# A change to a kernel

A Trainium2 kernel in raw Bass. Each change is traced through the code before it is run; then its result is given, and at the end why.

## The inputs

From the reference program:

~~~python
D_MODEL = 1024
BATCH = 1
SEQ = 256
DEPTH = 1
N_HEADS = 8
HEAD_DIM = 64
ATTN_WIDTH = N_HEADS * HEAD_DIM
MOBA_BLOCK = 256
MOBA_TOPK = 3
Q_CHUNK = 64
NUM_BUCKETS = 32
MAX_DISTANCE = 128
POOL_WINDOWS = (2, 4, 8, 16)
POOL_GROUPS = 4
POOL_GROUP_DIM = 128
POOL_WIDTH = POOL_GROUPS * POOL_GROUP_DIM
N_BRANCHES = 2
IN_COLS = 3 * ATTN_WIDTH + POOL_WIDTH + N_BRANCHES * D_MODEL
N_EXPERTS = 32
TOP_K = 4
D_EXPERT = D_MODEL
SWIGLU_LIMIT = 7.0
SWIGLU_ALPHA = 1.702
EXPERT_BLOCK = 128
PLE_DIM = 256
RMS_EPS = 1e-6
kernel_name = "hybrid_moba_pool_moe_block"
_drawn_inputs = setup_inputs
def setup_inputs(seed: int = 0) -> dict:
    key = jax.random.key(seed)
    ks = jax.random.split(key, 24)
    def nrm(k, shape, scale):
        return jax.random.normal(k, shape, jnp.float32) * scale
    D, E, F = D_MODEL, N_EXPERTS, D_EXPERT
    return {
        "x": nrm(ks[0], (BATCH, SEQ, D), 1.0),
        "p": nrm(ks[1], (DEPTH, BATCH, SEQ, PLE_DIM), 1.0),
        "rel_bias": nrm(ks[2], (NUM_BUCKETS, N_HEADS), 0.5),
        "norm_mix_g": 1.0 + nrm(ks[3], (DEPTH, D), 0.05),
        "w_in": nrm(ks[4], (DEPTH, D, IN_COLS), D ** -0.5),
        "pool_w": nrm(ks[5], (DEPTH, POOL_GROUPS, POOL_GROUP_DIM, POOL_GROUP_DIM), POOL_GROUP_DIM ** -0.5),
        "pool_scale": 1.0 + nrm(ks[6], (DEPTH, POOL_WIDTH), 0.1),
        "w_o_attn": nrm(ks[7], (DEPTH, ATTN_WIDTH, D), ATTN_WIDTH ** -0.5),
        "w_o_pool": nrm(ks[8], (DEPTH, POOL_WIDTH, D), POOL_WIDTH ** -0.5),
        "w_out": nrm(ks[9], (DEPTH, D, D), D ** -0.5),
        "norm_ffn_g": 1.0 + nrm(ks[10], (DEPTH, D), 0.05),
        "router_w": nrm(ks[11], (DEPTH, D, E), D ** -0.5),
        "router_b": nrm(ks[12], (DEPTH, E), 0.01),
        "w_gate_up": nrm(ks[13], (DEPTH, E, D, 2 * F), D ** -0.5),
        "b_gate_up": nrm(ks[14], (DEPTH, E, 2 * F), 0.02),
        "w_down": nrm(ks[15], (DEPTH, E, F, D), F ** -0.5),
        "b_down": nrm(ks[16], (DEPTH, E, D), 0.02),
        "norm_ple_g": 1.0 + nrm(ks[17], (DEPTH, D), 0.05),
        "w_ple_gate": nrm(ks[18], (DEPTH, D, D), D ** -0.5),
        "w_ple_proj": nrm(ks[19], (DEPTH, PLE_DIM, D), PLE_DIM ** -0.5),
        "norm_final_g": 1.0 + nrm(ks[20], (D,), 0.05),
    }
def setup_inputs(seed=0):
    import zlib
    import numpy as np
    out = dict(_drawn_inputs(seed))
    spreads = {}
    factors = {'router_b': 2.729, 'b_gate_up': 6.04, 'b_down': 6.945, 'norm_ple_g': 7.255}
    for name, (base, spread) in spreads.items():
        noise = np.random.default_rng([zlib.crc32(name.encode()), seed]).standard_normal(out[name].shape)
        drawn = base * np.exp(spread * noise) if base else spread * noise
        out[name] = __import__('jax').numpy.asarray(drawn.astype(out[name].dtype))
    for name, factor in factors.items():
        out[name] = (out[name] * factor).astype(out[name].dtype)
    return out
~~~

## The kernel

This version passes the check below. Parts that the changes do not touch are left out, as marked.

~~~python
import math
from contextlib import ExitStack
import numpy as np
import concourse.bass as bass
from concourse import mybir
P = 128
D = 1024
T = 256
TB = T // P
KD = D // P
HEADS = 8
DH = 64
AW = HEADS * DH
NW = 2 * D
BUCKETS = 32
MAX_DISTANCE = 128
WINDOWS = (2, 4, 8, 16)
GROUPS = len(WINDOWS)
E = 32
TOP_K = 4
SLOTS = 64
N_EXTRA = 16
LIMIT = 7.0
ALPHA = 1.702
PLE = 256
EPS = 1e-6
NEG = -3.0e38
BANK = 512
BLOCK = NW // KD
BLOCKS = (0, 1, 2, 3, 6, 7, 4, 5) + tuple(range(8, 16))
N_IN = len(BLOCKS)
UNSPLIT = 2
RAW, HI = 4, 3
PLACES = [(u % RAW, RAW + u % HI) for u in range(N_IN)] + [(7, 11), (8, 5), (9, 6), (10, 0)] \
    + [(1, 12), (2, 11), (3, 7), (4, 8)]
U_O, U_OUT = N_IN, N_IN + 4
C_MIX, C_FFN, C_PLE, C_POOL, C_RW, C_BGU = 0, 8, 16, 24, 28, 28 + KD * E
N_PACK = C_BGU + E * 16
ALU = mybir.AluOpType
ACT = mybir.ActivationFunctionType
AX = mybir.AxisListType.X
# ... lines 42 to 46 left out
    def __init__(self, eng, sem):
        self.eng, self.sem, self.n = eng, sem, 0
    def __call__(self, ins):
        ins.then_inc(self.sem, 1)
        self.n = self.n + 1
        self.eng.wait_ge(self.sem, self.n)
def wait_pos(eng, sem, value):
    if not isinstance(value, int) or value > 0:
        eng.wait_ge(sem, value)
def block_kernel(nc, x, x_t, p_t, pack, rel_bias, bucket_of, w_in, pool_w, w_o_attn, w_o_pool, w_out,
                 router_b, w_gate_up, w_down, b_down, w_ple_gate, w_ple_proj, norm_final_g, out):
    ctx = ExitStack()
    with ctx:
        def sb(name, shape, dt=F32):
            return ctx.enter_context(nc.sbuf_tensor(name, shape, dt))
        def sem(name):
            return ctx.enter_context(nc.semaphore(name))
        bias_rows = nc.dram_tensor("bias_rows", (HEADS, P, 384), F32).ap()
        def sb_split(name, *shape):
            at = (nc.sbuf_base + 31) // 32 * 32
            return sb(name, [P, *shape]), [
                nc.alloc_sbuf_tensor_at(f"{name}_split{i}", [P, NW], F32R, offset=at + 4 * NW * i)
                for i in range(math.prod(shape) // NW)]
        ring, ring_split = sb_split("ring", 20, NW)
# ... lines 71 to 126 left out
        lt_sb = pick[:, :, :, :].rearrange("p h b s -> p h (b s)")
        g_act, l_act, sg, hid = (mid[:, i * BANK:(i + 1) * BANK] for i in range(4))
        bd_half = (y_sb[0:E, :], hid[0:E, :])
        wpg = ring[:, 16:20, :].rearrange("p s (j n) -> p (s j) n", j=2)
        wpp = ring[:, 4, :].rearrange("p (j n) -> p j n", j=2)
        pt_sb = ring[:, 5, 0:512].rearrange("p (j t) -> p j t", j=2)
        fg_bc = ring[:, 5, 1024:2048]
        pproj = ring[:, 6, :].rearrange("p (b n) -> p b n", b=TB)
        gate_s = ring[:, 7, :].rearrange("p (b n) -> p b n", b=TB)
        hp_t = mid[:, :].rearrange("p (c b t) -> p c b t", c=KD, b=TB)
        def stat(a, n=1):
            return small[:, a:a + n]
        ps = ctx.enter_context(nc.psum_tensor("ps", [P, 8 * BANK], F32))
        def bank(b, n=1):
            return ps[:, b * BANK:(b + n) * BANK]
        s_xt = [sem(f"xt_landed{i}") for i in range(2)]
        s_norms, s_pack, s_pw, s_x, s_relb, s_rb, s_bd = (sem(n) for n in (
# ... lines 144 to 151 left out
        s_dn = [sem(f"down_landed{u}") for u in range(4)]
        s_dn_last = [sem(f"late_down_landed{u}") for u in range(4)]
        s_ple_proj, s_fg = sem("ple_proj_landed"), sem("final_g_landed")
        s_out = sem("out_stored")
        consts_made, eps_ready = sem("consts_made"), sem("eps_ready")
# ... lines 157 to 162 left out
        h_hi_ready, h_lo_ready = sem("h_hi_ready"), sem("h_lo_ready")
        unit_used, hi_ready, lo_ready = sem("w_in_unit_used"), sem("weight_hi_ready"), sem("weight_lo_ready")
        part_hi, last_lo_ready = sem("merged_hi_ready"), sem("last_weight_lo_ready")
        merged_full = sem("merged_full")
# ... lines 167 to 191 left out
        pickg_ready, selt_done, sel_ready = sem("pick_g_ready"), sem("sel_turned"), sem("sel_ready")
        gu_used, gu_out, gut_done, gut_read = (sem(n) for n in (
            "gu_used", "gu_evacuated", "gu_turned", "gu_turned_read"))
        glu_ready, sig_ready, hid_ready = sem("glu_ready"), sem("sigmoid_ready"), sem("hid_ready")
        dn_used, y_ready, scat_done, added = (sem(n) for n in ("down_used", "y_ready", "scatter_done", "added"))
        pproj_done, pproj_out = sem("ple_proj_done"), sem("ple_proj_evacuated")
        fin_sq, fin_sum, fin_sqrt, fin_rstd = (sem(n) for n in (
            "final_squares", "final_sum", "final_sqrt", "final_rstd"))
# ... lines 200 to 203 left out
        def two_chunks(w, u):
            return w[2 * u * P:(2 * u + 2) * P, :].rearrange("(j p) n -> p j n", p=P)
        def slot2(s):
            return ring[:, s, :].rearrange("p (j n) -> p j n", j=2)
        def landed(eng, u):
            if u < U_O:
                eng.wait_ge(s_win[u % RAW], 16 * (u // RAW + 1))
            elif u < U_OUT:
                eng.wait_ge(s_wo[(u - U_O) // 2], 32)
            else:
                eng.wait_ge(s_wout[(u - U_OUT) // 2], 32)
        def split_in(u):
            return u - UNSPLIT + 1
        def hi_of(u):
            return ring_split[PLACES[u][1]][:, :]
        def lo_of(u):
            return ring_split[PLACES[u][0]][:, :]
        @block.sync
        def _(sp):
            def load_gu(e, h, k, landed):
                src = w_gate_up[e] if isinstance(e, int) else w_gate_up[bass.ds(e, 1)].rearrange("o d f -> (o d) f")
                sp.dma_start(ring[:, 8 * h + k, :], src[k * P:(k + 1) * P, :]).then_inc(landed, 16)
            def load_down(e, u, landed):
                src = w_down[e] if isinstance(e, int) else w_down[bass.ds(e, 1)].rearrange("o d f -> (o d) f")
                sp.dma_start(slot2(16 + u), two_chunks(src, u)).then_inc(landed, 16)
# ... lines 229 to 234 left out
            def load_in(u):
                if u >= RAW:
                    sp.wait_ge(unit_used, u - RAW + 1)
                sp.dma_start(ring[:, PLACES[u][0], :], w_in[BLOCKS[u]]).then_inc(s_win[u % RAW], 16)
# ... lines 239 to 252 left out
            for u in range(6, N_IN):
                load_in(u)
                if u >= N_IN - 4:
                    i = u - (N_IN - 4)
                    sp.dma_start(slot2(PLACES[U_O + i][0]), two_chunks(*wo_units[i])).then_inc(s_wo[i // 2], 16)
            for i in range(4):
                sp.wait_ge(unit_used, min(N_IN - 2 + i, N_IN))
# ... lines 260 to 288 left out
            for half in range(2):
                sp.dma_start(bd_half[half], b_down[:, half * BANK:(half + 1) * BANK]).then_inc(s_bd, 16)
            def next_gu(e, h, chunks=range(KD)):
                for k in chunks:
                    sp.wait_ge(gu_used, (e - 2) * KD + k + 1)
                    load_gu(e, h, k, s_gu[h][k])
            def next_down(e):
                for u in range(4):
                    sp.wait_ge(dn_used, (e - 1) * 4 + u + 1)
                    load_down(e, u, s_dn[u])
            GU_FIRST = 2
            def next_both(e, h):
                next_gu(e, h, range(GU_FIRST))
                next_down(e - 2)
                next_gu(e, h, range(GU_FIRST, KD))
            next_gu(2, 0)
            next_gu(3, 1)
            next_down(1)
            with sp.Fori(2, E // 2 - 1) as it:
                for h in range(2):
                    next_gu(2 * it + h, h)
                    next_down(2 * it + h - 2)
            for h in range(2):
                next_both(E - 2 + h, h)
            sp.wait_ge(gu_used, (E - 1) * KD)
            next_down(E - 2)
            for u in range(4):
                sp.dma_start(slot2(u), two_chunks(w_down[E - 1], u)).then_inc(s_dn_last[u], 16)
            sp.dma_start(pt_sb, p_t.rearrange("(j p) t -> p j t", p=P)).then_inc(s_ple_proj, 16)
            sp.dma_start(wpp, w_ple_proj.rearrange("(j p) n -> p j n", p=P)).then_inc(s_ple_proj, 16)
            for u in range(4):
                sp.wait_ge(dn_used, (E - 2) * 4 + u + 1)
                sp.dma_start(slot2(16 + u), two_chunks(w_ple_gate, u)).then_inc(s_dn[u], 16)
            sp.dma_start(fg_bc, norm_final_g.partition_broadcast(P)).then_inc(s_fg, 16)
            sp.wait_ge(lists_ready, 1)
            n_extra = sp.value_load(lists[0:1, 2 * N_EXTRA:2 * N_EXTRA + 1], min_val=0, max_val=N_EXTRA)
            with sp.If(n_extra > 0):
                with sp.Fori(0, n_extra) as i:
                    e = sp.value_load(lists[0:1, bass.ds(i, 1)], min_val=0, max_val=E - 1)
                    sp.wait_ge(gu_used, (i + E) * KD)
                    for k in range(KD):
                        load_gu(e, 1, k, s_gu[1][k])
                    sp.wait_ge(dn_used, (i + E) * 4)
                    for u in range(4):
                        src = w_down[bass.ds(e, 1)].rearrange("o d f -> (o d) f")
                        sp.dma_start(slot2(u), two_chunks(src, u)).then_inc(s_dn_last[u], 16)
            for b in range(TB):
                sp.wait_ge(fin_ready, 2 * b + 2)
                sp.dma_start(out[b * P:(b + 1) * P, :], gate_s[:, b, :]).then_inc(s_out, 16)
            sp.wait_ge(s_out, 32)
        @block.gpsimd
        def _(pool):
# ... lines 341 to 369 left out
            for u in (U_OUT + 2, U_OUT + 3):
                pool.wait_ge(hi_ready, split_in(u))
                pool.tensor_tensor(lo_of(u), ring[:, PLACES[u][0], :], hi_of(u).bitcast(F32),
                                   ALU.subtract).then_inc(last_lo_ready, 1)
        @block.scalar
        def _(act):
# ... lines 376 to 389 left out
            act.activation(h_hi, h_t, ACT.Copy).then_inc(h_hi_ready, 1)
            def hi(u):
                landed(act, u)
                if u < U_O:
                    wait_pos(act, unit_used, u - HI + 1)
                elif u < U_OUT:
                    wait_pos(act, unit_used, (0, 14, 15, 13)[u - U_O])
                elif u == U_OUT:
                    act.wait_ge(pv_done, 2)
                else:
                    act.wait_ge(po_done, 4)
                act.activation(hi_of(u), ring[:, PLACES[u][0], :], ACT.Copy).then_inc(hi_ready, 1)
            act.wait_ge(sumsq_done, 1)
            act.wait_ge(eps_ready, 1)
            act.activation(row256[:, :], bank(4)[:, 0:T], ACT.Sqrt, bias=stat(0), scale=1.0 / D).then_inc(rms_sqrt, 1)
            act.wait_ge(bias_mm, 1)
            act.wait_ge(consts_made, 2)
            act.activation(bias_v[:, 0:256], bank(5)[0:HEADS, 0:256], ACT.Copy).then_inc(bias_copied, 1)
            for u in range(UNSPLIT, 10):
                hi(u)
            act.wait_ge(unit_used, 8)
            act.wait_ge(col_ready, 1)
            for b in range(TB):
                act.activation(v_n[:, b, :], bank(4 + b), ACT.Copy, scale=stat(2 + b)).then_inc(v_out, 1)
            def g_sigmoid(i):
                act.wait_ge(g_scaled, i + 1)
                g2 = g_t[:, 2 * i:2 * i + 2, :].rearrange("p c t -> p (c t)")
                act.activation(g2, g2, ACT.Sigmoid).then_inc(g_out, 1)
            hi(10)
            for i in range(8):
                g_sigmoid(i)
                if i < 7:
                    hi(11 + i)
                if i == 4:
                    act.wait_ge(max_ready, 1)
                    for h in range(HEADS):
                        act.activation(prob1[:, h, :], prob1[:, h, :], ACT.Exp, bias=stat(40 + h),
                                       accum_out=stat(56 + h)).then_inc(exp_done, 1)
                    act.wait_ge(max_ready, 2)
                    for h in range(HEADS):
                        act.activation(prob0[:, h, :], prob0[:, h, :], ACT.Exp, bias=stat(48 + h),
                                       accum_out=stat(64 + h)).then_inc(exp_done, 1)
            for i in (8, 9):
                act.wait_ge(pooled_done, i - 7)
                for j in range(2):
                    g = 2 * (i - 8) + j
                    last = act.activation(pool2_hi[:, g, :], bank(6 + i % 2)[:, j * T:(j + 1) * T], ACT.Copy,
                                          scale=consts[:, C_POOL + g:C_POOL + g + 1])
                last.then_inc(g_out, 1)
            for i in range(0, 6, 2):
                act.wait_ge(probt_done, i + 1)
                act.activation(prob_t[:, 4 * i:4 * i + 4, :].rearrange("p j q -> p (j q)"), bank(i),
                               ACT.Copy).then_inc(probt_out, 1)
            hi(U_O + 2)
            act.wait_ge(probt_done, 6)
            for i in range(2):
                act.wait_ge(pv_done, i + 1)
                act.activation(attn_hi[:, 2 * i:2 * i + 2, :].rearrange("p c t -> p (c t)"), bank(6 + i),
                               ACT.Copy).then_inc(attn_hi_out, 1)
            for u in range(U_O + 3, U_OUT + 4):
                hi(u)
            for jj in range(4):
                act.wait_ge(merged_full, jj + 1)
                act.activation(merged_hi[:, 2 * jj:2 * jj + 2, :].rearrange("p c t -> p (c t)"),
                               mid[:, jj * BANK:(jj + 1) * BANK], ACT.Copy).then_inc(part_hi, 1)
            def squares(b, cols, at):
                act.activation(xg[:, :, :, :].rearrange("p a c s -> p (a c s)")[:, cols], acc[:, b, cols], ACT.Square,
                               accum_out=stat(at)).then_inc(sq_ready, 1)
            def root(b, of, bias):
                act.activation(stat(10 + b), stat(of), ACT.Sqrt, bias=stat(bias), scale=1.0 / D).then_inc(sqrt_ready, 1)
            def normed(b):
                act.wait_ge(rstd_ready, b + 1)
                act.activation(hfn[:, b, :], acc[:, b, :], ACT.Copy, scale=stat(12 + b)).then_inc(norm_ready, 1)
            def logits_evac(b):
                act.wait_ge(logits_mm, b + 1)
                act.activation(lt_sb[:, b, :], bank(b)[:, 0:P], ACT.Copy).then_inc(logits_out, 1)
            for n in range(2):
                for b in range(TB):
                    act.wait_ge(x1_ready, 2 * n + b + 1)
                    if n + b:
                        act.wait_ge(sq_ready, 2 * n + b)
                    squares(b, slice(n * BANK, (n + 1) * BANK), 8 + b if n else (1, 4)[b])
                    if n:
                        act.wait_ge(sq_ready, 3 + b)
# ... lines 474 to 484 left out
            def sigmoid_glu(n):
                act.wait_ge(glu_ready, n + 1)
                act.activation(sg, g_act, ACT.Sigmoid, scale=ALPHA).then_inc(sig_ready, 1)
            def evac_gu(n):
                act.wait_ge(gu_used, n * KD + KD)
                wait_pos(act, gut_done, n)
                act.activation(gu_sb[:, :], bank(0, 2), ACT.Copy).then_inc(gu_out, 1)
            def evac_sel(n):
                act.wait_ge(selt_done, n + 1)
                act.wait_ge(scat_done, 2 * n + 2)
                act.activation(sel[:, :], bank(4)[:, 0:T], ACT.Copy).then_inc(sel_ready, 1)
            def evac_y(n):
                act.wait_ge(dn_used, n * 4 + 4)
                wait_pos(act, scat_done, 2 * n + 2)
                act.activation(y_sb[:, :], bank(7), ACT.Copy).then_inc(y_ready, 1)
            def evac_gathered(n):
                act.wait_ge(gath_done, n + 1)
                wait_pos(act, xt_done, n)
                act.activation(spare[:, :], bank(6), ACT.Copy).then_inc(xn_ready, 1)
            def act_step(e):
                sigmoid_glu(e - 1)
                evac_gu(e)
                evac_gathered(e + 1)
                evac_sel(e - 1)
                evac_y(e - 1)
            act.wait_ge(gates_ready, 1)
            evac_gathered(0)
            act.wait_ge(gates_turned, 1)
            act.activation(gate_rows, bank(5)[0:E, 0:T], ACT.Copy).then_inc(gate_rows_ready, 1)
            evac_gu(0)
            act.wait_ge(lists_ready, 1)
            evac_gathered(1)
            act_step(1)
            with act.Fori(2, E - 1) as e:
                act_step(e)
            sigmoid_glu(E - 2)
            evac_gu(E - 1)
            evac_sel(E - 2)
            evac_y(E - 2)
            sigmoid_glu(E - 1)
            evac_y(E - 1)
            evac_sel(E - 1)
            def evac_ple_proj(i):
                act.wait_ge(pproj_done, i + 1)
                act.activation(pproj[:, i // 2, i % 2 * BANK:(i % 2 + 1) * BANK], bank(i), ACT.Copy).then_inc(pproj_out, 1)
            evac_ple_proj(0)
            act.wait_ge(lists_ready, 1)
            n_extra = act.value_load(lists[0:1, 2 * N_EXTRA:2 * N_EXTRA + 1], min_val=0, max_val=N_EXTRA)
            with act.If(n_extra > 0):
                with act.Fori(0, n_extra) as i:
                    n = i + E
                    evac_gathered(n)
                    evac_sel(n)
                    evac_gu(n)
                    sigmoid_glu(n)
                    evac_y(n)
            evac_ple_proj(1)
            evac_ple_proj(2)
            for b in range(TB):
                act.wait_ge(x2_ready, b + 1)
                act.wait_ge(sq_ready, 4 + b)
                squares(b, slice(0, D), 8 + b)
                if b == 0:
                    evac_ple_proj(3)
            for b in range(TB):
                act.wait_ge(sq_ready, 5 + b)
                root(b, 8 + b, 0)
            for b in range(TB):
                act.wait_ge(rstd_ready, 3 + b)
                for n in range(2):
                    act.wait_ge(gate_done, 2 * b + n + 1)
                    act.activation(gate_s[:, b, n * BANK:(n + 1) * BANK], bank(2 * b + n), ACT.Sigmoid,
                                   scale=stat(12 + b)).then_inc(gate_out, 1)
                act.activation(stat(60 + b), stat(0), ACT.Sqrt)
                for n in range(2):
                    act.wait_ge(x3_ready, 2 * b + n + 1)
                    act.activation(hfn[:, b, n * BANK:(n + 1) * BANK], acc[:, b, n * BANK:(n + 1) * BANK], ACT.Square,
                                   accum_out=stat(16 + 2 * b + n)).then_inc(fin_sq, 1)
                act.wait_ge(fin_sum, b + 1)
                act.activation(stat(72 + b), stat(74 + b), ACT.Sqrt, bias=stat(0), scale=1.0 / D).then_inc(fin_sqrt, 1)
                if b == 0:
                    act.activation(stat(62), stat(0), ACT.Sigmoid)
                act.wait_ge(fin_rstd, b + 1)
                act.activation(gate_s[:, b, BANK:D], gate_s[:, b, BANK:D], ACT.Copy,
                               scale=stat(76 + b)).then_inc(fin_ready, 1)
        @block.tensor
        def _(pe):
            def mm(o, l, r, start, stop, **kw):
                return pe.matmul(o, l, r, start=start, stop=stop, **kw)
            pe.wait_ge(consts_made, 2)
            def three(o, w_hi, w_lo, x_hi, x_lo, start, stop, act_first=False):
                for i, (w, x) in enumerate(((w_hi, x_hi), (w_hi, x_lo), (w_lo, x_hi))):
                    l, r = (x, w) if act_first else (w, x)
                    last = mm(o, l, r, start and i == 0, stop and i == 2)
                return last
            for k in range(KD):
# ... lines 581 to 584 left out
                for j in range(2):
                    last = mm(ps[:, j * T:(j + 1) * T], ring[:, 0, k * BLOCK + j * P:k * BLOCK + (j + 1) * P],
                              h_t[:, k, :], k == 0 and j == 0, k == KD - 1, skip_group_check=True)
            last.then_inc(unit_used, 1)
            pe.wait_ge(squares_added, 1)
            mm(bank(4)[:, 0:T], ones[:, :], x_ss, True, True).then_inc(sumsq_done, 1)
            pe.wait_ge(s_relb, 32)
            mm(bank(5)[0:HEADS, 0:T], relb[:, :], onehot, True, True).then_inc(bias_mm, 1)
            landed(pe, 1)
            for j in range(2):
                for k in range(KD):
                    last = mm(bank(1)[:, j * T:(j + 1) * T], ring[:, 1, k * BLOCK + j * P:k * BLOCK + (j + 1) * P],
                              h_t[:, k, :], k == 0, k == KD - 1)
            last.then_inc(unit_used, 1)
# ... lines 599 to 603 left out
            def columns_unit(u, b):
                pe.wait_ge(lo_ready, split_in(u))
                for j in range(2):
                    for k in range(KD):
                        at = slice(k * BLOCK + j * P, k * BLOCK + (j + 1) * P)
                        last = three(bank(b)[:, j * T:(j + 1) * T], hi_of(u)[:, at], lo_of(u)[:, at],
                                     h_hi[:, k, :], h_lo[:, k, :], k == 0, k == KD - 1)
                return last.then_inc(unit_used, 1)
# ... lines 612 to 615 left out
            for u in (6, 7):
                pe.wait_ge(lo_ready, split_in(u))
                for b in range(TB):
                    for k in range(KD):
# ... lines 620 to 623 left out
            def g_pair(i):
                if i >= 2:
                    pe.wait_ge(g_scaled, i - 1)
                columns_unit(8 + i, 6 + i % 2)
# ... lines 628 to 631 left out
            for c in range(4):
                for h in range(2):
                    hp, r = 4 * h + c, slice(h * DH, (h + 1) * DH)
                    last = mm(ps[:, hp * T:(hp + 1) * T], q_t[r, c, P:T], k_t[r, c, :], True, True)
            last.then_inc(scores_done, 1)
            pe.wait_ge(v_out, 2)
            for c in range(4):
                for h in range(2):
                    hp, r = 4 * h + c, slice(h * DH, (h + 1) * DH)
                    last = mm(ps[:, 4 * BANK + hp * P:4 * BANK + (hp + 1) * P], q_t[r, c, 0:P], k_t[r, c, 0:P],
                              True, True)
            last.then_inc(scores_done, 1)
# ... lines 644 to 647 left out
            for i in (8, 9):
                pe.wait_ge(g_scaled, i - 1)
                for j in range(2):
                    g = 2 * (i - 8) + j
                    last = mm(bank(6 + i % 2)[:, j * T:(j + 1) * T], pw_sb[:, g, :], pooled[:, g, :], True, True)
                last.then_inc(pooled_done, 1)
            pe.wait_ge(prob_ready, 2)
# ... lines 655 to 663 left out
            for c in range(4):
                for b, kc in ((0, 0), (1, 0), (1, 1)):
                    for h in range(2):
                        hp = 4 * h + c
                        j = 3 * hp + (2 if b == 0 else kc)
                        last = mm(bank(6, 2)[h * DH:(h + 1) * DH, c * T + b * P:c * T + (b + 1) * P],
                                  v_n[:, kc, (2 * c + h) * DH:(2 * c + h + 1) * DH], prob_t[:, j, :],
                                  kc == 0, kc == b)
                if c % 2:
                    last.then_inc(pv_done, 1)
            for which, hi_in, lo_in, first, done in ((0, pool2_hi, pool2_lo, 0, po_done),
                                                     (1, attn_hi, attn_lo, 4, ao_done)):
                pe.wait_ge(attn_out if which else pool_lo_out, 2)
                pe.wait_ge(lo_ready, split_in(U_O + 2 * which + 1))
                for jj in range(4):
                    for j in range(2):
                        col = (2 * jj + j) * P
                        for k in range(4):
                            u, at = U_O + 2 * which + k // 2, slice(k % 2 * D + col, k % 2 * D + col + P)
                            last = three(bank(first + jj)[:, j * T:(j + 1) * T], hi_of(u)[:, at], lo_of(u)[:, at],
                                         hi_in[:, k, :], lo_in[:, k, :], k == 0, k == 3)
                    last.then_inc(done, 1)
            rw = consts[:, C_RW:C_RW + KD * E].rearrange("p (c e) -> p c e", c=KD)
            def turn_x(b, chunks):
                for c in chunks:
                    last = pe.transpose(bank(4 + 2 * b, 2)[:, c * P:(c + 1) * P], acc[:, b, c * P:(c + 1) * P],
                                        ident[:, :])
                last.then_inc(turned, 1)
            def w_out_part(b, n, chunks):
                for k in chunks:
                    u, at = U_OUT + 2 * n + k // 4, slice(k % 4 * BANK, (k % 4 + 1) * BANK)
                    if k % 4 == 0 and n == 0:
                        pe.wait_ge(lo_ready, split_in(u))
                    elif k % 4 == 0:
                        pe.wait_ge(last_lo_ready, k // 4 + 1)
# ... lines 699 to 704 left out
            def logits_t(b, chunks):
                for c in chunks:
                    q = c % 4
                    last = mm(bank(b)[E * q:E * (q + 1), 0:P], rw[:, c, :], hf_t[b][:, c, :], c < 4, c >= 4)
                if c == KD - 1:
                    last.then_inc(logits_mm, 1)
            def logits(b):
                pe.wait_ge(logits_out, b + 1)
                pe.transpose(bank(b)[:, P:2 * P], lt_sb[:, b, :], ident[:, :]).then_inc(logits_done, 1)
# ... lines 714 to 731 left out
            pe.wait_ge(chosen_ready, 1)
            mm(bank(2)[:, 0:E], tri[:, :], chosen[:, 0, :], True, True)
            mm(bank(2)[:, E:2 * E], ones[:, :], chosen[:, 0, :], True, False)
            pe.wait_ge(x1_ready, 4)
            turn_x(1, range(4, KD))
# ... lines 737 to 739 left out
            pe.wait_ge(chosen_ready, 2)
            mm(bank(2)[:, E:2 * E], tri[:, :], chosen[:, 1, :], False, True).then_inc(rank_done, 1)
            def gather(n, h, scattered):
                pe.wait_ge(pick_ready, n + 1)
                wait_pos(pe, added, 2 * scattered)
                wait_pos(pe, xg_ready, n)
                for b in range(TB):
                    for half in range(2):
                        last = mm(bank(6)[SLOTS * half:SLOTS * (half + 1), :], pick[:, h, b, :],
                                  hfn[:, b, half * BANK:(half + 1) * BANK], b == 0, b == TB - 1)
                last.then_inc(gath_done, 1)
            def turn_gathered(n):
                pe.wait_ge(xn_ready, n + 1)
                for c in range(4):
                    last = pe.transpose(bank(6)[:, c * P:(c + 1) * P], spare[:, c * P:(c + 1) * P], ident[:, :])
                last.then_inc(xt_done, 1)
            def turn_sel(n, scattered):
                pe.wait_ge(pickg_ready, n + 1)
                pe.wait_ge(added, 2 * scattered)
                for b in range(TB):
                    last = pe.transpose(bank(4)[:, b * P:(b + 1) * P],
                                        pick_g[:, b, :, :].rearrange("p a s -> p (a s)"), ident[:, :])
                last.then_inc(selt_done, 1)
            def gate_up(n, h, landed):
                pe.wait_ge(xg_ready, n + 1)
                wait_pos(pe, gu_out, n)
                for k in range(KD):
                    pe.wait_ge(s_gu[h][k], landed)
                    for q in range(4):
                        half = slice(SLOTS * (q % 2), SLOTS * (q % 2 + 1))
                        last = mm(bank(q // 2)[half, :], xg[:, h, k, :], ring[:, 8 * h + k, q * BANK:(q + 1) * BANK],
                                  k == 0, k == KD - 1)
                    last.then_inc(gu_used, 1)
            def down(n, scattered, landed, first=16, arrivals=s_dn):
                pe.wait_ge(hid_ready, n + 1)
                wait_pos(pe, added, 2 * scattered)
                hid4 = hid.rearrange("p (b q a s) -> p b q a s", b=2, q=2, a=2)
                for u in range(4):
                    pe.wait_ge(arrivals[u], landed)
                    for j in range(2):
                        k = 2 * u + j
                        for half in range(2):
                            last = mm(bank(7)[SLOTS * half:SLOTS * (half + 1), :], hid4[:, k // 4, k % 2, k // 2 % 2, :],
                                      slot2(first + u)[:, j, half * BANK:(half + 1) * BANK], k == 0, k == KD - 1)
                    last.then_inc(dn_used, 1)
            def turn_gu(n):
                pe.wait_ge(gu_out, n + 1)
                wait_pos(pe, gut_read, n)
                pairs = gu_sb[:, :].rearrange("p (t r k) -> p t r k", t=4, k=2)
                for kind in range(2):
                    for t in range(4):
                        last = pe.transpose(bank(2 + kind)[:, t * P:(t + 1) * P], pairs[:, t, :, kind], ident[:, :])
                last.then_inc(gut_done, 1)
            def scatter(n, scattered, gathered):
                pe.wait_ge(y_ready, n + 1)
                pe.wait_ge(sel_ready, n + 1)
                pe.wait_ge(added, 2 * scattered)
                for b in range(TB):
                    if b == 1:
                        pe.wait_ge(xg_ready, gathered)
                    for half in range(2):
                        r = slice(SLOTS * half, SLOTS * (half + 1))
                        last = mm(bank(4 + 2 * b + half), sel[r, b * P:(b + 1) * P], y_sb[r, :], True, True)
                    last.then_inc(scat_done, 1)
            pe.wait_ge(norm_ready, 2)
            gather(0, 0, 0)
            mm(bank(3)[0:1, 0:E], ones[:, 0:1], chosen[:, 0, :], True, False)
            mm(bank(3)[0:1, 0:E], ones[:, 0:1], chosen[:, 1, :], False, True).then_inc(count_done, 1)
            pe.wait_ge(gates_ready, 1)
            for b in range(TB):
# ... lines 810 to 820 left out
            for b in range(TB):
                for half in range(2):
                    last = mm(bank(4 + 2 * b + half), gate_rows[:, b * P:(b + 1) * P], bd_half[half], True, True)
                last.then_inc(scat_done, 1)
            def pe_step(e, h, gu_landed):
                gate_up(e, h, gu_landed)
                gather(e + 1, 1 - h, e)
                turn_sel(e - 1, e)
                down(e - 1, e, e * 16)
                turn_gathered(e + 1)
                turn_gu(e)
                scatter(e - 1, e, e + 2)
            pe_step(1, 1, 16)
            with pe.Fori(1, E // 2 - 1) as it:
                for h in range(2):
                    pe_step(2 * it + h, h, it * 16 + 16)
            pe_step(E - 2, 0, 8 * E)
            gate_up(E - 1, 1, 8 * E)
            turn_sel(E - 2, E - 1)
            down(E - 2, E - 1, 16 * (E - 1))
            turn_gu(E - 1)
            scatter(E - 2, E - 1, E)
            down(E - 1, E, 16, 0, s_dn_last)
            turn_sel(E - 1, E)
            def ple_proj(b, n):
                for k in range(2):
                    last = mm(bank(2 * b + n), pt_sb[:, k, b * P:(b + 1) * P], wpp[:, k, n * BANK:(n + 1) * BANK],
                              k == 0, k == 1)
                last.then_inc(pproj_done, 1)
            pe.wait_ge(s_ple_proj, 32)
            ple_proj(0, 0)
            scatter(E - 1, E, E)
            pe.wait_ge(lists_ready, 1)
            n_extra = pe.value_load(lists[0:1, 2 * N_EXTRA:2 * N_EXTRA + 1], min_val=0, max_val=N_EXTRA)
            with pe.If(n_extra > 0):
                with pe.Fori(0, n_extra) as i:
                    n = i + E
                    gather(n, 1, n + 1)
                    turn_sel(n, n + 1)
                    turn_gathered(n)
                    pe.wait_ge(pproj_out, 1)
                    gate_up(n, 1, i * 16 + (E // 2 + 1) * 16)
                    turn_gu(n)
                    down(n, n + 1, i * 16 + 32, 0, s_dn_last)
                    scatter(n, n + 1, n + 1)
            ple_proj(0, 1)
            ple_proj(1, 0)
            pe.wait_ge(x2_ready, 1)
            turn_x(0, range(KD))
            ple_proj(1, 1)
            for b in range(TB):
                pe.wait_ge(turned_out, 5 + b)
                for n in range(2):
                    pe.wait_ge(pproj_out, 2 * b + n + 1)
                    for k in range(KD):
                        pe.wait_ge(s_dn[k // 2], 16 * E)
                        last = mm(bank(2 * b + n), hp_t[:, k, b, :], wpg[:, k, n * BANK:(n + 1) * BANK],
                                  k == 0, k == KD - 1)
                    last.then_inc(gate_done, 1)
                    if b == 0 and n == 0:
                        pe.wait_ge(x2_ready, 2)
                        turn_x(1, range(KD))
        @block.vector
        def _(dve):
            chain = Chain(dve, dve_chain)
            tt, ts, stt = dve.tensor_tensor, dve.tensor_scalar, dve.scalar_tensor_tensor
            dve.memset(stat(0), EPS).then_inc(eps_ready, 1)
            dve.wait_ge(s_norms, 16)
            for c in range(1, KD, 2):
                dve.wait_ge(s_xt[c // 4], 16)
                ts(h_t[:, c, :], x_raw[:, c, :], consts[:, C_MIX + c:C_MIX + c + 1], None,
                   ALU.mult).then_inc(h_ready[1], 1)
            for c in range(1, KD, 2):
                tt(x_sq[:, c, :], x_raw[:, c, :], x_raw[:, c, :], ALU.mult).then_inc(squared, 1)
            dve.wait_ge(squared, KD)
            dve.tensor_reduce(x_ss, x_sq.rearrange("p c t -> p t c"), AX, ALU.add).then_inc(squares_added, 1)
            dve.wait_ge(h_hi_ready, 1)
            tt(h_lo, h_t, h_hi.bitcast(F32), ALU.subtract).then_inc(h_lo_ready, 1)
            def lo(u):
                dve.wait_ge(hi_ready, split_in(u))
                tt(lo_of(u), ring[:, PLACES[u][0], :], hi_of(u).bitcast(F32), ALU.subtract).then_inc(lo_ready, 1)
            dve.wait_ge(rms_sqrt, 1)
            dve.reciprocal(row256[:, :], row256[:, :]).then_inc(row_ready, 1)
            lo(2)
            dve.wait_ge(cnt_ready, 1)
            for g, w in enumerate(WINDOWS):
                last = dve.reciprocal(inv_cnt[:, g, 0:w], inv_cnt[:, g, 0:w])
            last.then_inc(inv_ready, 1)
            dve.wait_ge(row_turned, 1)
            dve.tensor_copy(stat(2, 2), bank(5)[:, 0:T:P]).then_inc(col_ready, 1)
            rstd2 = row256[:, :].unsqueeze(1).to_broadcast([P, 2, T])
            def times_rstd(out, b):
                return tt(out, bank(b).rearrange("p (c t) -> p c t", c=2), rstd2, ALU.mult)
            dve.wait_ge(row_ready, 1)
            for j in range(2):
                dve.wait_ge(unit_used, 1 + j)
                times_rstd(q_t[:, 2 * j:2 * j + 2, :], j).then_inc(qk_out, 1)
                lo(3 + j)
            for j in range(2):
                dve.wait_ge(unit_used, 3 + j)
                times_rstd(k_t[:, 2 * j:2 * j + 2, :], 2 + j).then_inc(qk_out, 1)
# ... lines 922 to 928 left out
            def scale_g(i):
                dve.wait_ge(unit_used, 9 + i)
                times_rstd(g_t[:, 2 * i:2 * i + 2, :], 6 + i % 2).then_inc(g_scaled, 1)
            def masked_scores(i, prob, src, bs):
                dve.wait_ge(s_bias_in, 32)
                dve.wait_ge(scores_done, i + 1)
                chain(stt(out=prob, in0=src.rearrange("p (h k) -> p h k", h=HEADS), scalar=DH ** -0.5, in1=bs,
                          op0=ALU.mult, op1=ALU.add))
            def maxima(i, prob):
                chain(dve.tensor_reduce(stat(24 + 8 * i, 8), prob, AX, ALU.max))
                ts(stat(40 + 8 * i, 8), stat(24 + 8 * i, 8), -1.0, None, ALU.mult).then_inc(max_ready, 1)
            def over_sums(i, prob):
                dve.wait_ge(exp_done, 8 + 8 * i)
                chain(dve.reciprocal(stat(24 + 8 * i, 8), stat(56 + 8 * i, 8)))
                tt(prob, prob, stat(24 + 8 * i, 8).unsqueeze(2).to_broadcast([P, HEADS, prob.shape[2]]),
                   ALU.mult).then_inc(prob_ready, 1)
            for i in range(8):
                scale_g(i)
                if i < 5:
                    lo(11 + i)
                if i == 2:
                    masked_scores(0, prob1, ps[:, 0:4 * BANK], bias)
                if i == 3:
                    maxima(0, prob1)
                if i == 4:
                    masked_scores(1, prob0, ps[:, 4 * BANK:6 * BANK], bias[:, :, P:T])
                    maxima(1, prob0)
                if i == 6:
                    over_sums(0, prob1)
                    over_sums(1, prob0)
            lo(U_O)
            for i in range(2):
                dve.wait_ge(g_out, 9 + i)
                for j in range(2):
                    g = 2 * i + j
                    last = stt(out=pool2_lo[:, g, :], in0=bank(6 + i)[:, j * T:(j + 1) * T],
                               scalar=consts[:, C_POOL + g:C_POOL + g + 1], in1=pool2_hi[:, g, :].bitcast(F32),
                               op0=ALU.mult, op1=ALU.subtract)
                last.then_inc(pool_lo_out, 1)
            for i in range(1, 6, 2):
                dve.wait_ge(probt_done, i + 1)
                dve.tensor_copy(prob_t[:, 4 * i:4 * i + 4, :].rearrange("p j q -> p (j q)"),
                                bank(i)).then_inc(probt_out, 1)
            lo(U_O + 1)
            lo(U_O + 2)
            for i in range(2):
                dve.wait_ge(attn_hi_out, i + 1)
                tt(attn_lo[:, 2 * i:2 * i + 2, :].rearrange("p c t -> p (c t)"), bank(6 + i),
                   attn_hi[:, 2 * i:2 * i + 2, :].rearrange("p c t -> p (c t)").bitcast(F32),
                   ALU.subtract).then_inc(attn_out, 1)
            lo(U_O + 3)
            dve.wait_ge(g_out, 10)
            for jj in range(4):
                dve.wait_ge(po_done, jj + 1)
                m = mid[:, jj * BANK:(jj + 1) * BANK]
                chain(tt(m, bank(jj), g_t[:, 8 + 2 * jj:10 + 2 * jj, :].rearrange("p c t -> p (c t)"), ALU.mult))
                if jj == 0:
                    lo(U_OUT)
            lo(U_OUT + 1)
            for jj in range(4):
                dve.wait_ge(ao_done, jj + 1)
                m = mid[:, jj * BANK:(jj + 1) * BANK]
                chain(tt(branch, bank(4 + jj), g_t[:, 2 * jj:2 * jj + 2, :].rearrange("p c t -> p (c t)"),
                         ALU.mult))
# ... lines 993 to 999 left out
            def turned_evac(n, b, col, view, first=0, chunks=KD):
                dve.wait_ge(turned, n + 1)
                tt(view[:, first:first + chunks, :],
                   bank(4 + 2 * b, 2).rearrange("p (c t) -> p c t", c=KD)[:, first:first + chunks, :],
                   consts[:, col + first:col + first + chunks].unsqueeze(2).to_broadcast([P, chunks, P]),
                   ALU.mult).then_inc(turned_out, 1)
            def make_rstd(n, b):
                dve.wait_ge(sqrt_ready, n + 1)
                dve.reciprocal(stat(12 + b), stat(10 + b)).then_inc(rstd_ready, 1)
                dve.wait_ge(rstd_ready, n + 1)
# ... lines 1010 to 1026 left out
            def add_piece(b, n):
                cols = slice(n * BANK, (n + 1) * BANK)
                dve.wait_ge(wout_done, 2 * n + b + 1)
                tt(acc[:, b, cols], acc[:, b, cols], bank(2 * b + n), ALU.add).then_inc(x1_ready, 1)
# ... lines 1031 to 1048 left out
            def column(table, e):
                one = table[:, :, e:e + 1] if isinstance(e, int) else table[:, :, bass.ds(e, 1)]
                return one.to_broadcast([P, TB, SLOTS])
            def make_pick(n, h, e, gathered, first=0):
                wait_pos(dve, gath_done, gathered)
                slots = iota1[:, 0:SLOTS] if isinstance(first, int) else iota1[:, bass.ds(first, SLOTS)]
                tt(pick[:, h, :, :], slots.unsqueeze(1).to_broadcast([P, TB, SLOTS]), column(rank1, e),
                   ALU.is_equal).then_inc(pick_ready, 1)
            def make_pick_g(n, h, e):
                wait_pos(dve, selt_done, n)
                dve.wait_ge(pick_ready, n + 1)
                for a in range(2):
                    ins = tt(pick_g[:, :, a, :], pick[:, h, :, :], column(gates, e), ALU.mult)
                ins.then_inc(pickg_ready, 1)
            def xg_evac(n, h, served):
                dve.wait_ge(xt_done, n + 1)
                wait_pos(dve, gu_used, served * KD)
                tt(xg[:, h, :, :].rearrange("p (a c) s -> p a c s", a=2),
                   bank(6).rearrange("p (c a s) -> p a c s", c=4, a=2),
                   consts[:, C_FFN:C_FFN + KD].rearrange("p (a c) -> p a c", a=2).unsqueeze(3)
                   .to_broadcast([P, 2, 4, SLOTS]), ALU.mult).then_inc(xg_ready, 1)
            bgu = consts[:, C_BGU:C_BGU + 16 * E].rearrange("p (e k t) -> p e k t", e=E, k=2)
            def expert_bias(e, kind):
                one = bgu[:, e, kind, :] if isinstance(e, int) else \
                    bgu[:, bass.ds(e, 1), kind, :].rearrange("p o t -> p (o t)")
                return one.unsqueeze(2).to_broadcast([P, 8, SLOTS])
            def swiglu(n, e):
                def tiles(x):
                    return x.rearrange("p (t s) -> p t s", s=SLOTS)
                dve.wait_ge(gut_done, n + 1)
                chain(tt(tiles(g_act), tiles(bank(2)), expert_bias(e, 0), ALU.add))
                ts(g_act, g_act, LIMIT, None, ALU.min).then_inc(glu_ready, 1)
                tt(tiles(l_act), tiles(bank(3)), expert_bias(e, 1), ALU.add).then_inc(gut_read, 1)
                dve.wait_ge(gut_read, n + 1)
                chain(ts(l_act, l_act, LIMIT, -LIMIT, ALU.min, ALU.max))
                dve.wait_ge(glu_ready, n + 1)
# ... lines 1085 to 1089 left out
            def add_back(j):
                for b in range(TB):
                    dve.wait_ge(scat_done, 2 * j + b + 1)
                    tt(acc[:, b, :], acc[:, b, :], bank(4 + 2 * b, 2), ALU.add).then_inc(added, 1)
# ... lines 1094 to 1129 left out
            def dve_step(e, h):
                swiglu(e - 1, e - 1)
                add_back(e - 1)
                make_pick(e + 1, 1 - h, e + 1, e)
                xg_evac(e + 1, 1 - h, e)
                make_pick_g(e, h, e)
# ... lines 1136 to 1172 left out
            for b in range(TB):
                for n in range(2):
                    cols = slice(n * BANK, (n + 1) * BANK)
                    dve.wait_ge(gate_out, 2 * b + n + 1)
                    dve.wait_ge(pproj_out, 2 * b + n + 1)
                    chain(tt(gate_s[:, b, cols], gate_s[:, b, cols], pproj[:, b, cols], ALU.mult))
                    tt(acc[:, b, cols], acc[:, b, cols], gate_s[:, b, cols], ALU.add).then_inc(x3_ready, 1)
# ... lines 1180 to 1185 left out
                dve.wait_ge(fin_rstd, b + 1)
                ts(gate_s[:, b, 0:BANK], gate_s[:, b, 0:BANK], stat(76 + b), None, ALU.mult).then_inc(fin_ready, 1)
def kernel(**inputs):
    from concourse import bacc
    from concourse.bass_utils import run_bass_kernel_spmd
    def f(name, *shape):
        return np.ascontiguousarray(inputs[name]).reshape(shape)
# ... lines 1193 to 1214 left out
    args = {n: nc.dram_tensor(f"in_{n}", a.shape, mybir.dt.from_np(a.dtype), kind="ExternalInput").ap()
            for n, a in arrays.items()}
    out = nc.dram_tensor("out_0", (T, D), F32, kind="ExternalOutput").ap()
# ... lines 1218 to 1221 left out
~~~

## The check

Each version is built for the chip and then run in the instruction-level simulator with its race detector on. The run must end, and the outputs must be finite and agree with the reference within bounds. A version can fail by a data race, a semaphore race, a deadlock, NaN or inf, wrong values, a read of memory that it has not written, or a refusal by the build. The simulator fills memory that was never written with NaN and refuses most reads of bytes that still belong to an earlier tile. The race detector takes semaphore waits and drains, with what follows from them, as order. Queue order serves between TensorE's matmuls and transposes, except in the row-tile case below; on another engine it does not order a compute instruction's write after an earlier compute instruction's read, whatever the distance. It also counts as data races, when nothing orders them, two engines on one PSUM bank and 32-partition quadrant, reads included; two matmuls from different row tiles of one tiling mode into one bank and quadrant; and two Pool instructions in which different Q7 cores both read or both write the same 16 partitions, the cores being counted from each operand's start partition. A wait on an engine's compute instruction covers its earlier compute instructions. Most reads of SBUF or PSUM bytes last written under another tensor's name are refused, padding included.

## Change 1, to the kernel above

~~~diff
--- before.py
+++ after.py
@@ -897,7 +897,7 @@
             dve.wait_ge(h_hi_ready, 1)
             tt(h_lo, h_t, h_hi.bitcast(F32), ALU.subtract).then_inc(h_lo_ready, 1)
             def lo(u):
-                dve.wait_ge(hi_ready, split_in(u))
+                pass
                 tt(lo_of(u), ring[:, PLACES[u][0], :], hi_of(u).bitcast(F32), ALU.subtract).then_inc(lo_ready, 1)
             dve.wait_ge(rms_sqrt, 1)
             dve.reciprocal(row256[:, :], row256[:, :]).then_inc(row_ready, 1)
~~~

### Trace

1. The diff has one hunk, inside `lo(u)` on the vector queue. It replaces `dve.wait_ge(hi_ready, split_in(u))` with `pass`. The following subtract stays: it reads `ring[:, PLACES[u][0], :]` and `hi_of(u)`, writes `lo_of(u)`, and increments `lo_ready`. It touches the ring slots in `PLACES` and the semaphores `hi_ready` and `lo_ready`. No shape, index or PSUM bank changes.

2. What the wait carried. `hi(u)` on the scalar queue first calls `landed(act, u)`, then, for most units, makes a wait on `unit_used`, then writes `hi_of(u)` with `.then_inc(hi_ready, 1)`. So `hi_ready >= u - 1` told the vector engine three things: the raw weights of unit u have landed, the high part is written, and the scalar engine has finished reading the raw slot. The last one matters because `lo_of(u)` lies in the same raw slot, through `ring_split[PLACES[u][0]]`.

3. First call, `lo(2)`. `PLACES[2]` is (2, 4 + 2 % 3) = (2, 6). The subtract reads raw slot 2 and split slot 6 and writes split slot 2, 8192 bytes per partition each. The old wait was `hi_ready >= 1`, met by `hi(2)`.

4. Does an earlier vector wait order `hi(2)` before `lo(2)`? The vector queue has passed `s_norms`, `s_xt`, `squared`, `h_hi_ready >= 1` and `rms_sqrt >= 1`. The scalar queue increments `rms_sqrt` on the Sqrt of `bank(4)`, then waits for `bias_mm` and `consts_made`, copies the bias, and only then starts `for u in range(UNSPLIT, 10): hi(u)`. A wait on an engine's compute instruction covers its earlier compute instructions, and `hi(2)` is later. Nothing orders it.

5. Could timing still put the high part first? After `rms_sqrt` the vector engine has only `dve.reciprocal(row256...)` over 256 columns, then `lo(2)`. The scalar engine has three waits, a 256-column copy and a 2048-column copy; the Trainium skill's ScalarE page puts a 2048-column activation near 2 µs. The subtract most likely starts before `hi(2)` has finished. Even a lucky schedule leaves no order.

6. Is the DMA of unit 2 ordered before the vector read of slot 2? It increments `s_win[2]`. The printed vector lines wait on no `s_win`, and the PE work behind `rms_sqrt` uses unit 0 and the squares. The skill's DMA page says only the full completion count shows that data has landed, and that DMAs do not complete FIFO per issuing engine. The lines at PE 581-584 are left out, but the `sumsq_done` chain printed shows no need of unit 2. This pair too appears unordered.

7. Conflicts at unit 2: slot 6, scalar write against vector read; slot 2, scalar read in `hi(2)` against vector write in `lo(2)`. In the second, if the vector engine goes first, the raw weights are already overwritten when the high part is taken. If slot 6 has not been written under its split name, the read would also meet fill or another tensor's bytes; who used slot 6 before is in left-out lines.

8. Middle trip, `lo(11)` after `scale_g(0)`: `PLACES[11]` is (3, 6). The wait before it is `unit_used >= 9`. `hi(11)` needs `unit_used >= 9` as well, then runs after `g_sigmoid(0)`, which itself waits for `g_scaled >= 1`. So `hi(11)` begins only after `scale_g(0)` finishes, just when `lo(11)` is free to start. The same two slots conflict again.

9. Last trip, `lo(21)`: `PLACES[21]` is (2, 11), old wait `hi_ready >= 20`. The vector queue reaches it after `po_done >= 4`, while `hi(21)` itself waits for `act.wait_ge(po_done, 4)`. Again both are released together.

10. Does anything deadlock? `lo_ready` is still incremented once per call, so the PE waits on it are met. `hi_ready` is still counted and the Pool waits on it stand. The scalar engine waits on `unit_used`, which still advances. No cycle appears. `lo_ready` keeps its one vector incrementer, so its count meaning stays; it no longer implies the high part for the PE reads of `hi_of(u)`, which adds scalar-to-PE conflicts.

11. Weighing. The certain fault on every schedule is the missing order between the scalar `hi(2)` and the vector `lo(2)` on slots 6 and 2, met at the very first call. An unwritten or foreign-name read, or NaN from fill, is possible in that same instruction, and depends on timing and left-out lines. The forecast is a data race at `lo(2)`.

Verdict before the run: it fails with a data race (chance of passing: 2 in 100).

### Result

The version failed with a data race.

~~~text
RaceCondition: Single-core race (core 0)
READ(ring) without proper synchronization with prior op WRITE(ring) that updates w_in_landed2 to 16, but this READ only waited on w_in_landed2 >= 0. The prior op is SDMA packets on HWDGE queue of SP (qSPDynamicHW) engines 0,1,2,3,4,5,6,7,8,9,10,11,12,13,14,15 (#5 on engine 0).
Prior Instruction I-80 :  SP DMACopy out=[dt.float32@ring_set+4096:[[40960, 128], [1, 2048]]] in=[dt.float32@in_w_in_set+524288:[[2048, 128], [1, 2048]]] queue=qSPDynamicHW mode=Copy oob_is_err=True cce_op=AluOpType.bypass single_packet=False ant_dge_precooked=True  update:S[w_in_landed2]+=16
Current Instruction I-3075 : DVE TensorTensor out=[dt.float32r@ring_split2_51_set:[[2048, 128], [1, 2048]]] in=[dt.float32@ring_set+4096:[[40960, 128], [1, 2048]], dt.float32@ring_split6_55_set:[[2048, 128], [1, 2048]]] op=AluOpType.subtract  update:S[weight_lo_ready]++1
~~~

## Why change 1 failed

Another version passed the same check. Against the failing version (the hunks that bear on the fault; 8 others are left out):

~~~diff
--- before.py
+++ after.py
@@ -897,7 +893,7 @@
             dve.wait_ge(h_hi_ready, 1)
             tt(h_lo, h_t, h_hi.bitcast(F32), ALU.subtract).then_inc(h_lo_ready, 1)
             def lo(u):
-                pass
+                dve.wait_ge(hi_ready, split_in(u))
                 tt(lo_of(u), ring[:, PLACES[u][0], :], hi_of(u).bitcast(F32), ALU.subtract).then_inc(lo_ready, 1)
             dve.wait_ge(rms_sqrt, 1)
             dve.reciprocal(row256[:, :], row256[:, :]).then_inc(row_ready, 1)
~~~

The one hunk shown, reversed, is the fault: `pass` stands where `dve.wait_ge(hi_ready, split_in(u))` stood. The vector queue waited on no `s_win`. For unit 2 its only proof that the raw weights had landed was indirect: `hi(u)` calls `landed(act, u)` and then increments `hi_ready`. For u = 2, `landed` asks `s_win[2]` for 16, and `split_in(2)` is 1.

Without that wait, I-3075 is `lo(2)`. `PLACES[2]` is (2, 6), which matches output `ring_split2`, input `ring` at element 4096 (2 × 2048) and input `ring_split6`. `PLACES[14]` is also (2, 6), but I-80 brings `w_in_landed2` only to 16, the first load of that slot. The vector engine's knowledge of it is "`>= 0`", hence the race with I-80.

The deciding rule is the check's: between a DMA and a compute engine, only semaphore waits and drains, with what follows from them, give order. The Trainium skill's DMA page agrees that only the full count proves landing.

The restored wait is a cure. It orders the load, the high part's write and the scalar read of the raw slot before `lo(u)` overwrites that slot. A chip is exposed too, since its engines are unsynchronized: `lo(2)` would likely subtract a high part not yet written, and `hi(2)` could then read the remainder as weights (not run).

The trace in hindsight. The forecast was right. Step 2 decided it by listing what `hi_ready` carried, and step 6 named the reported pair, the load of unit 2 against the vector read of slot 2. The result settles step 6's "appears unordered": it is unordered.

Step 11 put the scalar `hi(2)` against `lo(2)` first. That pair is unordered as well, but the message names the load. The passing version has neither fault, because the restored wait covers both.

Step 5's timing is an estimate. Step 7's doubt about earlier contents of slot 6 and step 10's claim of one incrementer for `lo_ready` rest partly on left-out lines. The result leaves those open.

To carry over. When a wait between two compute engines is removed, list the DMA landings that the signalling engine had waited for, as well as its own writes and reads. Then check whether the waiting engine has any other path to those landings.
